# A change to a kernel

A Trainium2 kernel in raw Bass. Each change is traced through the code before it is run; then its result is given, and at the end why.

## The inputs

From the reference program:

~~~python
D_MODEL = 1024
BATCH = 1
SEQ = 1024
DEPTH = 1
D_MIX = D_MODEL
RWKV_HEAD = 64
RWKV_HEADS = 8
RWKV_WIDTH = RWKV_HEADS * RWKV_HEAD
DECAY_LORA = 64
ICLR_LORA = 64
GATE_LORA = 128
MLA_HEADS = 8
MLA_NOPE = 64
MLA_ROPE = 32
MLA_V = 64
MLA_WIDTH = MLA_HEADS * MLA_V
Q_LORA = 384
KV_LORA = 256
ROPE_BASE = 10000.0
ATTN_BLOCK = 128
D_FF = 4 * D_MODEL
ALPHA = (2 * DEPTH) ** 0.25
BETA = (8 * DEPTH) ** -0.25
LN_EPS = 1e-5
RMS_EPS = 1e-6
GN_EPS = 64e-5
RWKV_SPLITS = [RWKV_WIDTH, RWKV_WIDTH, RWKV_WIDTH, DECAY_LORA, ICLR_LORA, GATE_LORA]
MLA_SPLITS = [Q_LORA, KV_LORA, MLA_ROPE]
RWKV_COLS = sum(RWKV_SPLITS)
MLA_COLS = sum(MLA_SPLITS)
IN_COLS = RWKV_COLS + MLA_COLS
kernel_name = "hymba_rwkv7_mla_deepnorm_layer"
_drawn_inputs = setup_inputs
def setup_inputs(seed: int = 0) -> dict:
    key = jax.random.key(seed)
    ks = jax.random.split(key, 26)
    f32 = jnp.float32
    nrm = lambda k, shape, s: jax.random.normal(k, shape, f32) * s
    L = DEPTH
    x = jax.random.normal(ks[0], (BATCH, SEQ, D_MODEL), f32)
    offset = jax.random.randint(ks[1], (BATCH, 1), 0, 4096, dtype=jnp.int32)
    positions = (offset + jnp.arange(SEQ, dtype=jnp.int32)[None, :]).astype(jnp.int32)
    return {
        "x": x,
        "positions": positions,
        "w_in": nrm(ks[2], (L, D_MODEL, IN_COLS), D_MODEL ** -0.5),
        "shift_mu": jax.random.uniform(ks[3], (L, RWKV_COLS), f32),
        "decay_w0": jax.random.uniform(ks[4], (L, RWKV_WIDTH), f32, -5.0, 1.0),
        "decay_w2": nrm(ks[5], (L, DECAY_LORA, RWKV_WIDTH), 0.1),
        "iclr_a0": nrm(ks[6], (L, RWKV_WIDTH), 0.5),
        "iclr_a2": nrm(ks[7], (L, ICLR_LORA, RWKV_WIDTH), 0.1),
        "gate_g2": nrm(ks[8], (L, GATE_LORA, RWKV_WIDTH), GATE_LORA ** -0.5),
        "k_k": 0.85 + nrm(ks[9], (L, RWKV_WIDTH), 0.05),
        "k_a": 1.0 + nrm(ks[10], (L, RWKV_WIDTH), 0.05),
        "r_k": nrm(ks[11], (L, RWKV_HEADS, RWKV_HEAD), 0.1),
        "lnx_g": 1.0 + nrm(ks[12], (L, RWKV_WIDTH), 0.1),
        "lnx_b": nrm(ks[13], (L, RWKV_WIDTH), 0.01),
        "q_norm_g": 1.0 + nrm(ks[14], (L, Q_LORA), 0.1),
        "w_uq": nrm(ks[15], (L, Q_LORA, MLA_HEADS * (MLA_NOPE + MLA_ROPE)), Q_LORA ** -0.5),
        "kv_norm_g": 1.0 + nrm(ks[16], (L, KV_LORA), 0.1),
        "w_ukv": nrm(ks[17], (L, KV_LORA, MLA_HEADS * (MLA_NOPE + MLA_V)), KV_LORA ** -0.5),
        "w_out": nrm(ks[18], (L, D_MIX, D_MODEL), BETA * D_MIX ** -0.5),
        "ln1_g": 1.0 + nrm(ks[19], (L, D_MODEL), 0.1),
        "ln1_b": nrm(ks[20], (L, D_MODEL), 0.01),
        "w_ffn1": nrm(ks[21], (L, D_MODEL, D_FF), D_MODEL ** -0.5),
        "w_ffn2": nrm(ks[22], (L, D_FF, D_MODEL), BETA * D_FF ** -0.5),
        "ln2_g": 1.0 + nrm(ks[23], (L, D_MODEL), 0.1),
        "ln2_b": nrm(ks[24], (L, D_MODEL), 0.01),
    }
def setup_inputs(seed=0):
    import zlib
    import numpy as np
    out = dict(_drawn_inputs(seed))
    spreads = {}
    factors = {'decay_w2': 5.632,
     'k_k': 61.592,
     'k_a': 17.667,
     'lnx_g': 8.275,
     'lnx_b': 64.0,
     'q_norm_g': 8.0,
     'kv_norm_g': 7.917,
     'ln1_b': 5.671,
     'ln2_b': 5.711}
    for name, (base, spread) in spreads.items():
        noise = np.random.default_rng([zlib.crc32(name.encode()), seed]).standard_normal(out[name].shape)
        drawn = base * np.exp(spread * noise) if base else spread * noise
        out[name] = __import__('jax').numpy.asarray(drawn.astype(out[name].dtype))
    for name, factor in factors.items():
        out[name] = (out[name] * factor).astype(out[name].dtype)
    return out
~~~

## The kernel

This version passes the check below. Parts that the changes do not touch are left out, as marked.

~~~python
from contextlib import ExitStack
import numpy as np
import concourse.bass as bass
from concourse import mybir
ALU = mybir.AluOpType
ACT = mybir.ActivationFunctionType
F32 = mybir.dt.float32
F32R = mybir.dt.float32r
I32 = mybir.dt.int32
AX_X = mybir.AxisListType.X
P = 128
D = 1024
S = 1024
KT = D // P
TT = S // P
HALF = 512
NH = 8
HD = 64
# ... lines 19 to 21 left out
QL, KVL = 384, 256
QLT, KVLT = QL // P, KVL // P
SLABS = 20
T_R, T_K, T_V, T_WA, T_G, T_CQ, T_CKV, T_PE = 0, 4, 8, 12, 13, 14, 17, 19
# ... lines 26 to 51 left out
class Steps:
# ... lines 53 to 61 left out
    def wait(self, n=None):
        self.eng.wait_ge(self.sem, self.base + (self.n if n is None else n))
# ... lines 64 to 72 left out
    def at(self, name, kb, shape, dtype=F32):
        return self.nc.alloc_sbuf_tensor_at(name, shape, dtype, offset=BASE + int(kb * KB))
def sems(nc, ctx, *names):
    return [ctx.enter_context(nc.semaphore(n)) for n in names]
# ... lines 77 to 87 left out
def clear_released(nc):
    numbers = sorted(nc.released_uncleared_semaphores)
# ... lines 90 to 106 left out
def up_product(nc, outs, w, i, lat_hi, lat_lo, tiles):
    cut = slice(i * P, (i + 1) * P)
    for n, c in enumerate(tiles):
        for m, (ww, r) in enumerate(((w[1], lat_hi), (w[1], lat_lo), (w[2], lat_hi))):
            lhs = ww[:, n, :, :].rearrange("p h d -> p (h d)")[:, cut]
            for b, out in enumerate(outs):
                last = nc.tensor.matmul(out, lhs, r[c][:, b * HALF:(b + 1) * HALF], start=n == 0 and m == 0,
                                        stop=n == len(tiles) - 1 and m == 2)
    return last
def input_projection(nc, mem, k, t, x, w_in, positions):
# ... lines 117 to 122 left out
    hT, cols, ident, ps = k.hT, k.cols, k.ident, k.ps
# ... lines 124 to 129 left out
    k.w_key = up_weights(mem, "w_key", 26, 34, [P, KVLT, NH, HD])
    k.w_val = up_weights(mem, "w_val", 86, 82, [P, KVLT, NH, HD])
    k.w_nope_raw = mem.at("w_nope_raw", 76, [P, QLT, NH, HD])
    k.lat_hi = [mem.at(f"latent_hi{c}", kb, [P, S], F32R) for c, kb in enumerate((38, 42, 46, 50, 114))]
    k.lat_lo = [mem.at(f"latent_lo{c}", kb, [P, S], F32R) for c, kb in enumerate((94, 98, 102, 14, 18))]
# ... lines 135 to 162 left out
    LATENTS = ((T_CQ, QLT, C_QG, QL), (T_CKV, KVLT, C_KVG, KVL))
    Z, A_, W, X = 4, 6, 6, 4
# ... lines 165 to 173 left out
    flat = lambda b: ps[:, b:b + 2, :].rearrange("p b n -> p (b n)")
# ... lines 175 to 182 left out
    with ExitStack() as ctx:
# ... lines 184 to 211 left out
        def _(sp):
# ... lines 213 to 223 left out
            for g in range(P // GROUP):
                sp.dma_start(head_rows[GROUP * g:GROUP * (g + 1):GROUP // 2, :], k.d_ones_block[0:P:HD, :]).then_inc(rows_set, 16)
# ... lines 226 to 229 left out
            def slab_leaves(j, n):
                if n >= FIRST_ROT:
                    sp.wait_ge(h_mixed[j], n + 1)
                    slab = 2 * PAIR[n] + j
                    dst = k.r_d[:, slab - T_R, :] if slab < T_K else k.v_d[:, slab - T_V, :]
                    sp.dma_start(dst, rotating[j][:]).then_inc(slab_out[j], 16)
# ... lines 236 to 297 left out
            sp.wait_ge(nope_in, 16 * QLT)
        @block.tensor
        def _(pe):
# ... lines 301 to 418 left out
            pe.wait_ge(latents_lo, QLT + KVLT)
# ... lines 420 to 427 left out
        def _(act):
            A = nc.scalar.activation
            for n in range(2 * KT):
# ... lines 431 to 433 left out
                A(x_hi[:, kt, g * HALF:(g + 1) * HALF], ps[:, bank, :], ACT.Copy).then_inc(xhi_done, 1)
                if n == KT - 1:
                    act.wait_ge(w_in_sem[1], 16)
                    A(w_hi[1][:], w_raw[1][:], ACT.Copy).then_inc(w_whi[1], 1)
            act.wait_ge(keep_done, 1)
            def evict(n, j):
                act.wait_ge(slab_mm[j], n + 1)
                if n > FIRST_ROT:
                    act.wait_ge(slab_out[j], 16 * (n - FIRST_ROT))
                slab = 2 * PAIR[n] + j
                A(place(n, j), flat(2 * j), ACT.Identity, scale=keep[:, slab:slab + 1]).then_inc(h_scaled[j], 1)
            def key_squares(c):
# ... lines 446 to 448 left out
                if c == 2:
                    act.wait_ge(latents_lo, QLT + KVLT)
# ... lines 451 to 458 left out
            def round_latents(cs):
                for c in cs:
                    act.wait_ge(normed, c + 1)
                    A(k.lat_hi[c][:], hT[:, T_CQ + c, :], ACT.Copy).then_inc(latents_hi, 1)
            def rates(c):
                act.wait_ge(z_mm, c + 1)
                if c == 0:
                    act.wait_ge(normed, QLT)
# ... lines 467 to 473 left out
                A(all_of(logw), flat(Z), ACT.Sigmoid, bias=cols[:, C_W0 + c:C_W0 + c + 1]).then_inc(logw_done, 1)
                act.wait_ge(a_mm, c + 1)
                A(all_of(beta[c % 2]), flat(A_), ACT.Sigmoid, bias=cols[:, C_A0 + c:C_A0 + c + 1]).then_inc(rate_done, 1)
# ... lines 477 to 497 left out
            for n, (tile0, tiles, _, _) in enumerate(LATENTS):
# ... lines 499 to 502 left out
                A(square[:, n:n + tiles, :], hT[:, tile0:tile0 + tiles, :], ACT.Square).then_inc(squared, 1)
            evict(3, 0)
            for n, (_, _, _, width) in enumerate(LATENTS):
                act.wait_ge(sum_mm, n + 1)
                act.wait_ge(init, 2)
                A(root[n][:], flat(4 + 2 * n), ACT.Sqrt, scale=1.0 / width, bias=rms_eps[:]).then_inc(rooted, 1)
# ... lines 509 to 541 left out
            act.wait_ge(up_in, 16 * (QLT + KVLT))
            act.wait_ge(beta_ready, RT)
            for raw, hi, _ in (k.w_rot, k.w_key):
                A(hi[:], raw[:], ACT.Copy).then_inc(up_hi, 1)
            evict(TRIPS - 1, 1)
            act.wait_ge(val_in, 16 * KVLT)
            A(k.w_val[1][:], k.w_val[0][:], ACT.Copy).then_inc(val_hi, 1)
        @block.vector
        def _(dve):
# ... lines 551 to 559 left out
            def mix(j, n):
                dve.wait_ge(h_scaled[j], n + 1)
                slab = 2 * PAIR[n] + j
                dst = place(n, j)[:, 1:S]
                V.scalar_tensor_tensor(dst, flat(2 * j)[:, 0:S - 1], cols[:, C_MU + slab:C_MU + slab + 1], dst,
# ... lines 565 to 590 left out
            def add_squares():
                for j in range(2):
                    dve.wait_ge(h_mixed[j], 3)
                for n, (_, tiles, _, _) in enumerate(LATENTS):
                    dve.wait_ge(squared, n + 1)
                    for c in range(1, tiles):
# ... lines 597 to 599 left out
                        if c < tiles - 1:
# ... lines 601 to 613 left out
            def normalise(n):
                step.wait()
                tile0, tiles, gain, _ = LATENTS[n]
                for c in range(tiles):
# ... lines 618 to 620 left out
            def latent_rest(cs):
                for c in cs:
                    dve.wait_ge(latents_hi, c + 1)
                    V.tensor_tensor(k.lat_lo[c][:], hT[:, T_CQ + c, :], k.lat_hi[c][:].bitcast(F32), ALU.subtract)\
# ... lines 625 to 642 left out
            def keys(c):
                dve.wait_ge(spread, c + 1)
                dve.wait_ge(key_rate, c + 1)
                if c == 0:
                    dve.wait_ge(normed, QLT + KVLT)
# ... lines 648 to 650 left out
                V.scalar_tensor_tensor(all_of(kk), hT[:, T_K + c, :], cols[:, C_KK + c:C_KK + c + 1], flat(W),
# ... lines 652 to 659 left out
            def mask_low(c):
# ... lines 661 to 666 left out
                V.tensor_tensor(low[:], chunked(flat(X)), strict, ALU.mult).then_inc(low_ready, 1)
            def later_rests():
                for n, (raw, hi, lo) in enumerate((k.w_rot, k.w_key)):
# ... lines 670 to 689 left out
            def pair(n, first, second):
                mix(0, n)
                split(0, n + 1)
                first()
# ... lines 694 to 705 left out
            pair(5, lambda: (keys(0), latent_rest(range(QLT))),
                 lambda: (decay_keys(0), latent_rest(range(QLT, QLT + KVLT)), key_norm(1), decay_sum(1)))
# ... lines 708 to 725 left out
def mla(nc, mem, k, t):
    input_projection(nc, mem, k, t, *k.layer_in)
    hT, ident, ones, ps = k.hT, k.ident, k.ones, k.ps
    ym_hi, ym_lo = k.ym_hi, k.ym_lo
    lat_hi, lat_lo = k.lat_hi, k.lat_lo
    SETS = 3
    v_all = mem.at("v_all", 118, [P, TT, NH, HD])
# ... lines 733 to 736 left out
    probs = [mem.at(f"probs{n}", 70 + 2 * n, [P, HALF]) for n in range(3)]
    late_t = (mem.at("late_probs_t_03", 134, [P, 4, HALF]), mem.at("late_probs_t_45", 197, [P, 2, HALF]),
              mem.at("late_probs_t_67", 201, [P, 2, HALF // 2]))
    early_t = (mem.at("early_probs_t_01", 76, [P, 2, HALF]), mem.at("early_probs_t_23", 80, [P, 2, HALF // 2]))
# ... lines 741 to 746 stand in the diff
    outer = mem.at("outer", 30, [P, NB, 256])
    k.own_merge = mem.at("own_merge", 111, [P, 12, CH], I32)
    k.eye = mem.at("eye", 114, [P, CH])
# ... lines 750 to 762 left out
    stage_hi = [mem.at(f"stage_hi{j}", 54 + 8 * j, [P, S], F32R) for j in range(2)]
# ... lines 764 to 777 left out
    nope_d, rope_d, key_d = ([dram(f"{n}_d{j}", [NH * rows, S]) for j in range(2)]
                             for n, rows in (("nope", HD), ("rope", ROPE), ("kn", HD)))
# ... lines 780 to 783 left out
    PAIRS = ((4, 5), (6, 7), (2, 3))
    flat = lambda pair, rows=slice(0, P): ps[rows, pair[0]:pair[0] + 2, :].rearrange("p b n -> p (b n)")
    lo64, hi64, pe32, sw32 = slice(0, 64), slice(64, 128), slice(64, 96), slice(96, 128)
# ... lines 787 to 796 stand in the diff
    BANK_T, BANK_Y = 4, 6
    QUERY = lambda i: TT - 1 - i
    blocks_of = lambda i, u: QUERY(i) + 1 if i >= TT // 2 else (4 if u == 2 * i else QUERY(i) - 3)
    group_of = lambda i: LATER if i < TT // 2 else EARLIER
    def landing(i, u):
# ... lines 802 to 804 left out
        elif u == 2 * i:
# ... lines 806 to 808 left out
        return [(tile[:, 0:n, at * P:(at + 1) * P], first, n) for tile, first, n, at in out if n > 0]
    FRONT = (("rot", 0), ("key", 0), ("value", 0), ("value", 1), ("nope", 0), ("value", 2), ("rot", 1), ("value", 3),
             ("nope", 1), ("key", 1), ("nope", 2))
# ... lines 812 to 818 stand in the diff
        kind, i = name
        j, _ = STAGE[name]
        rows = ROPE if kind == "rope" else HD
        first = HD if kind == "rope" else 0
        heads = range(P // rows * i, P // rows * (i + 1))
        out = []
        for src, sets_, far in ((stage_hi[j], k_hi if kind == "key" else q_hi, 0),
                                (stage_lo[j], k_lo if kind == "key" else q_lo, 1)):
            for a, h in enumerate(heads):
                if h < SETS:
                    out.append((sets_[h][first:first + rows, :], src[rows * a:rows * a + rows, :]))
            left = [a for a, h in enumerate(heads) if h >= SETS]
            if left:
                dst = {"nope": nope_d, "rope": rope_d, "key": key_d}[kind][far]
                at = rows * heads[left[0]]
                n = rows * len(left)
                out.append((dst[at:at + n, :], src[P - n:P, :]))
        return out
    def moved(name):
        j, n = STAGE[name]
        return 16 * sum(len(pieces(x)) - 2 * (i in (1, 2)) for i, x in enumerate(STAGED[:n + 1]) if STAGE[x][0] == j)
# ... lines 840 to 843 left out
    with ExitStack() as ctx:
        solve_in, solve_done, x_out, small_in, first_in = sems(
            nc, ctx, "b_solve_in", "b_solve_done", "b_x_out", "b_small_in", "b_first_in")
        causal_in, key_ready, causal_rr, zeroed, zeros_out, turns_in, reloaded = sems(
# ... lines 848 to 861 stand in the diff
        y_read = sems(nc, ctx, "b_y_read_late", "b_y_read_early")
        y_ready, y_split, y_moved = sems(nc, ctx, "b_y_ready", "b_y_split", "b_y_moved")
        block = ctx.enter_context(nc.Block())
        @block.sync
        def _(sp):
            def turn(i):
                sp.wait_ge(rot_out, i + 1)
                if i:
                    sp.wait_ge(rot_sum, i)
                for a in range(P // 16):
                    src = 16 * (a ^ 1)
                    sp.dma_start(rope_b[16 * a:16 * a + 16, :], rot_raw[src:src + 16, :]).then_inc(turn_in, 16)
            def stage_leaves(name, of, done):
                _, n = STAGE[name]
                sp.wait_ge(staged_hi, n + 1)
                sp.wait_ge(staged_lo, n + 1)
                for dst, src in of(name):
                    dst = dst.bitcast(F32) if dst.dtype == F32R else dst
                    sp.dma_start(dst, src.bitcast(F32)).then_inc(done, 16)
            def leaves(name):
                stage_leaves(name, pieces, stage_out[STAGE[name][0]])
            def load(h):
                z = h % SETS
                for name in (("nope", h // 2), ("key", h // 2), ("rope", h // 4)):
                    sp.wait_ge(stage_out[STAGE[name][0]], moved(name))
                sp.wait_ge(s_done, NU * (h - SETS + 1))
                for n, (q, kk) in enumerate(((q_hi, k_hi), (q_lo, k_lo))):
                    for dst, src in ((q[z][0:HD, :], nope_d[n][HD * h:HD * (h + 1), :]),
                                     (q[z][HD:HD + ROPE, :], rope_d[n][ROPE * h:ROPE * (h + 1), :]),
                                     (kk[z][0:HD, :], key_d[n][HD * h:HD * (h + 1), :])):
                        sp.dma_start(dst.bitcast(F32), src).then_inc(set_in[z], 16)
            turn(0)
            sp.dma_start(causal[:], t["causal"]).then_inc(causal_in, 16)
            leaves(STAGED[0])
            for name in STAGED[1:3]:
                stage_leaves(name, first_pieces, head0_in)
            for name in STAGED[1:3]:
                stage_leaves(name, other_pieces, stage_out[STAGE[name][0]])
            turn(1)
            for name in STAGED[3:5]:
                leaves(name)
            sp.wait_ge(values_taken, RT)
# ... lines 904 to 917 stand in the diff
                if h == 4:
                    for j in range(2):
                        sp.wait_ge(stage_out[j], moved(STAGED[len(STAGED) - 2 + j]))
                    sp.wait_ge(late_made, LATE_ALL)
                    for dst, src in ((hT[:, T_K:T_K + RT, :], k.key_d), (hT[:, T_R:T_R + RT, :], k.r_d),
                                     (k.kk_all[:], k.kk_d)):
                        sp.dma_start(dst, src).then_inc(reloaded, 16)
# ... lines 925 to 934 left out
                if h >= 5:
                    sp.wait_ge(s_done, NU * (h + 1))
                    dst, src = ((k.cum_all, k.cum_d), (k.beta_all, k.beta_d))[h - 5]
                    sp.dma_start(dst[:], src).then_inc(reloaded, 16)
                if h == 6:
                    sp.wait_ge(x_out, 32 * NB)
                    sp.dma_start(k.first_v[:], k.v_d[:, :, 0:CH]).then_inc(first_in, 16)
                    for x, dst in zip((k.inv_t_d, k.inv_d, k.low_d), k.first_tiles):
                        for p in range(2):
                            own = slice(64 * p, 64 * p + 64)
                            sp.dma_start(dst[own, :, :], matrices(x)[:, 0, p].rearrange("c r j -> r c j"))\
                                .then_inc(first_in, 16)
                rows = slice(64 * (h % 2), 64 * (h % 2) + 64)
                if h == 2:
                    sp.wait_ge(zeros_out, 16 * len(clear_parts))
                    sp.wait_ge(late_made, LATE_ALL)
                sp.wait_ge(y_split, 4 * h + 4)
                for c in range(2):
                    for dst, src in ((ym_hi, k.att_hi), (ym_lo, k.att_lo)):
                        sp.dma_start(k.quarters(dst, rows, h // 2, c).bitcast(F32),
                                     src[64 * c:64 * c + 64, :].rearrange("p (a j) -> p a j", a=2).bitcast(F32))\
                            .then_inc(y_moved, 16)
            sp.wait_ge(y_moved, 64 * (NH - 1))
# ... lines 958 to 961 left out
        def _(pe):
            mm = nc.tensor.matmul
            def left(name):
                kind, i = name
                if kind == "value":
                    pe.wait_ge(values_taken, i + 1)
                elif kind == "rot":
                    pe.wait_ge(rot_out, i + 1)
                else:
                    pe.wait_ge(staged_lo, STAGE[name][1] + 1)
            def claim(name):
                at = FRONT.index(name)
                if at >= 3:
                    left(FRONT[at - 3])
                return PAIRS[PLACE[name][0]]
            def queries(i, banks):
                pe.wait_ge(nope_split, 1)
                return up_product(nc, [ps[:, b, :] for b in banks], w_nope, i, lat_hi, lat_lo, range(QLT))
            def rotary(i, banks):
                return up_product(nc, [ps[:, b, :] for b in banks], k.w_rot, i, lat_hi, lat_lo, range(QLT))
            def keys_of(i, banks):
                return up_product(nc, [ps[:, b, :] for b in banks], k.w_key, i, lat_hi, lat_lo, range(QLT, QLT + KVLT))
            def values(i, banks):
                for b in range(2):
                    at = slice((2 * i + b) * P, (2 * i + b + 1) * P)
                    for c in range(KVLT):
                        for n, (r, w) in enumerate(((lat_hi, w_val[1]), (lat_lo, w_val[1]), (lat_hi, w_val[2]))):
                            last = mm(ps[:, banks[b], :], r[QLT + c][:, at],
                                      w[:, c, :, :].rearrange("p h d -> p (h d)"),
                                      start=c == 0 and n == 0, stop=c == KVLT - 1 and n == 2)
                return last
# ... lines 993 to 1005 stand in the diff
                    pe.wait_ge(head0_in, 64)
                elif h < SETS:
                    for name in (("nope", h // 2), ("key", h // 2), ("rope", 0)):
                        pe.wait_ge(stage_out[STAGE[name][0]], moved(name))
                else:
                    pe.wait_ge(set_in[h % SETS], 96 * (h // SETS))
            def scores(h, i):
# ... lines 1013 to 1016 left out
                for u in UNITS[i]:
# ... lines 1018 to 1020 left out
                    elif n == 2:
                        left(FRONT[8])
                    first = 4 * P if i < TT // 2 and u % 2 else 0
                    width = blocks_of(i, u) * P
                    diag = u == UNITS[i][-1]
                    keys, out = slice(first, first + width), ps[:, u % 4, 0:width]
# ... lines 1027 to 1031 left out
            def turn_probs(h, i):
                for u in UNITS[i]:
                    n = NU * h + u
                    pe.wait_ge(exp_done, n + 1)
                    if n >= 2:
                        pe.wait_ge(evicted[u % 2], n // 2)
                    elif n == 0:
                        left(FRONT[9])
                    for j in range(blocks_of(i, u)):
                        last = nc.tensor.transpose(ps[:, BANK_T + u % 2, j * P:(j + 1) * P],
                                                   probs[n % 3][:, j * P:(j + 1) * P], ident[:])
                    last.then_inc(t_done, 1)
            def pv(h, g, kts):
                if kts[0] == 0:
                    for e in range(2):
                        pe.wait_ge(evicted[e], NU // 2 * h + (4, 6)[g])
# ... lines 1048 to 1058 stand in the diff
                        if kt > q0 + 1:
                            continue
                        if g == LATER:
                            src, at = ((late_t[0][:, kt, :], 4) if kt < 4 else (late_t[1][:, kt - 4, :], 4) if kt < 6
                                       else (late_t[2][:, kt - 6, :], 6))
                        else:
                            src, at = (early_t[0][:, kt, :], 0) if kt < 2 else (early_t[1][:, kt - 2, :], 2)
                        lo = max(kt, q0) * P
                        last = mm(ps[64 * c:64 * c + 64, BANK_Y + g, lo - q0 * P:2 * P], v_all[:, kt, h, :],
                                  src[:, lo - at * P:(q0 + 2 - at) * P], start=kt == 0, stop=kt == q0 + 1)
                if kts[-1] == (7, 3)[g]:
                    last.then_inc(pv_done[g], 1)
            def inverse_out(h, g):
                pe.wait_ge(inverse_ready[g], h + 1)
                for c in range(2):
                    last = mm(ps[64 * c:64 * c + 64, BANK_Y + g, 2 * P:4 * P], ones[:, 0:HD],
                              inverse_diag[c][:].rearrange("p j q -> p (j q)"), start=True, stop=True)
                last.then_inc(y_done[g], 1)
            for name in FRONT[EARLY:11]:
                front(name)
            pe.wait_ge(causal_rr, 2)
# ... lines 1080 to 1110 stand in the diff
        def _(act):
            A_ = nc.scalar.activation
            def stage_free(name):
                j, n = STAGE[name]
                if n >= 2:
                    act.wait_ge(stage_out[j], moved(STAGED[n - 2]))
                if n in (3, 4):
                    act.wait_ge(head0_in, 64)
                return j
            def stage_product(name):
                pair, n = PLACE[name]
                j = stage_free(name)
# ... lines 1123 to 1132 stand in the diff
                    stage_free(LATE[h])
                act.wait_ge(late_made, late_count(h, b))
                A_(stage_hi[j][:, halves[b]], ps[:, BANK_Y + b, :], ACT.Copy).then_inc((late_hi, staged_hi)[b], 1)
            def stage_rope(i):
                j = stage_free(("rope", i))
                act.wait_ge(rot_sum, i + 1)
                A_(stage_hi[j][:], rope_a[:], ACT.Copy).then_inc(staged_hi, 1)
            def rotary_out(i):
# ... lines 1141 to 1143 left out
                if i:
                    act.wait_ge(turn_in, P * i)
                    act.wait_ge(rot_sum, i)
                A_(rot_raw[:], flat(PAIRS[pair]), ACT.Copy).then_inc(rot_out, 1)
            def values_out(i):
                pair, n = PLACE[("value", i)]
                act.wait_ge(made[pair], made_by(("value", i)))
                for b in range(2):
                    last = A_(v_all[:, 2 * i + b, :, :].rearrange("p h d -> p (h d)"), ps[:, PAIRS[pair][b], :], ACT.Copy)
                last.then_inc(values_taken, 1)
            def exps_of(h, i):
                act.wait_ge(bias_ready, TT * h + i + 1)
                qt = QUERY(i)
                for m, u in enumerate(UNITS[i]):
                    n = NU * h + u
                    if n >= 3:
                        act.wait_ge(t_done, n - 2)
                    width = blocks_of(i, u) * P
                    A_(probs[n % 3][:, 0:width], ps[:, u % 4, 0:width], ACT.Exp, bias=bias[:, qt:qt + 1], scale=SCALE,
# ... lines 1163 to 1176 stand in the diff
                    act.wait_ge(y_ready, 2 * h)
                else:
                    act.wait_ge(rot_sum, 2)
                A_(k.att_q[g][:], ps[:, BANK_Y + g, :], ACT.Copy).then_inc(y_read[g], 1)
            def sweep(h):
                for i in range(TT):
# ... lines 1183 to 1198 stand in the diff
                        A_(k.first_decay[:], k.cum_all[:, :, 0:CH], ACT.Exp, scale=-EXP_M05)
                        A_(k.first_undecay[:], k.cum_all[:, :, 0:CH], ACT.Exp, scale=EXP_M05).then_inc(first_exps, 1)
            rotary_out(0)
            for i, table in enumerate((cos4, sin4)):
                act.dma_start(table[:], k.trig_d[i]).then_inc(turns_in, 16)
            A_(w_nope[1][:], w_nope[0][:], ACT.Copy).then_inc(nope_hi, 1)
            stage_product(("key", 0))
            values_out(0)
            values_out(1)
            stage_product(("nope", 0))
            stage_rope(0)
            values_out(2)
            rotary_out(1)
# ... lines 1212 to 1220 stand in the diff
            V = nc.vector
            def rotate(i):
                dve.wait_ge(turns_in, 32)
                dve.wait_ge(rot_out, i + 1)
                V.tensor_tensor(rope_a[:], rot_raw[:], cos4[:], ALU.mult).then_inc(turned, 1)
                dve.wait_ge(turn_in, P * (i + 1))
                V.tensor_tensor(rope_b[:], rope_b[:], sin4[:], ALU.mult).then_inc(turned, 1)
                dve.wait_ge(turned, 2 * i + 2)
                V.tensor_tensor(rope_a[:], rope_a[:], rope_b[:], ALU.add).then_inc(rot_sum, 1)
            def rest(name, banks=None):
                j, n = STAGE[name]
                dve.wait_ge(staged_hi, n + 1)
                src = rope_a[:] if name[0] == "rope" else flat(banks or PAIRS[PLACE[name][0]])
                V.tensor_tensor(stage_lo[j][:], src, stage_hi[j][:].bitcast(F32), ALU.subtract).then_inc(staged_lo, 1)
            def maxima(h, i):
# ... lines 1236 to 1240 left out
                if len(UNITS[i]) == 2:
                    V.tensor_scalar(bias[:, qt:qt + 1], tops[:, 0, qt:qt + 1], tops[:, 1, qt:qt + 1], -SCALE, ALU.max, ALU.mult)\
                        .then_inc(bias_ready, 1)
                else:
# ... lines 1245 to 1258 stand in the diff
                row_sums = sums[:, 0, of]
                if g == LATER:
                    step.mark(V.tensor_tensor(total[:], sums[:, 0, of], sums[:, 1, of], ALU.add))
# ... lines 1262 to 1265 left out
                if h or g == EARLIER:
# ... lines 1267 to 1272 left out
            def rest_late(h, b):
                j, n = STAGE[LATE[h]]
                if b:
                    dve.wait_ge(staged_hi, n + 1)
                else:
                    dve.wait_ge(late_hi, sorted(LATE).index(h) + 1)
                V.tensor_tensor(stage_lo[j][:, halves[b]], ps[:, BANK_Y + b, :], stage_hi[j][:, halves[b]].bitcast(F32),
                                ALU.subtract).then_inc((late_lo, staged_lo)[b], 1)
# ... lines 1281 to 1283 left out
            V.tensor_tensor(w_nope[2][:], w_nope[0][:], w_nope[1][:].bitcast(F32), ALU.subtract).then_inc(nope_split, 1)
            rest(("key", 0))
# ... lines 1286 to 1290 left out
            rest(("nope", 0))
            rest(("rope", 0))
            dve.wait_ge(causal_in, 16)
            V.tensor_copy(causal_r[:], causal[:]).then_inc(causal_rr, 1)
# ... lines 1295 to 1301 stand in the diff
                    if i < TT - 1:
                        maxima(h, i + 1)
                        evict(h, i)
                    else:
# ... lines 1306 to 1318 stand in the diff
            invert(NH - 1, EARLIER)
            dve.wait_ge(first_exps, 1)
            V.tensor_tensor(k.first_rd[:], hT[:, T_R:T_R + RT, 0:CH], k.first_decay[:], ALU.mult)
            V.tensor_tensor(k.first_kd[:], hT[:, T_K:T_K + RT, 0:CH], k.first_undecay[:], ALU.mult)
        @block.gpsimd
        def _(pool):
            G = nc.gpsimd
            def head_leaves(h):
                if h:
                    pool.wait_ge(y_moved, 64 * h)
                for g in range(2):
                    part = slice(HALF // 2, HALF) if g == LATER else slice(0, HALF // 2)
                    y = k.att_q[g]
                    pool.wait_ge(y_read[g], h + 1)
# ... lines 1333 to 1341 left out
            pool.wait_ge(rot_out, 2)
            pool.wait_ge(staged_hi, STAGE[("rope", 0)][1] + 1)
            pool.wait_ge(staged_lo, STAGE[("rope", 0)][1] + 1)
            G.tensor_tensor(rope_a[:], rot_raw[:], cos4[:], ALU.mult).then_inc(turned, 1)
            pool.wait_ge(turn_in, P * 2)
            G.tensor_tensor(rope_b[:], rope_b[:], sin4[:], ALU.mult).then_inc(turned, 1)
            pool.wait_ge(turned, 4)
            G.tensor_tensor(rope_a[:], rope_a[:], rope_b[:], ALU.add).then_inc(rot_sum, 1)
            step = k.pool_steps.on(pool)
            def solve_steps(js):
                for j in js:
# ... lines 1353 to 1357 left out
                    rest = solve[:, :, 0:j, j + 1:SB]
                    step.mark(G.tensor_tensor(rest, rest, part, ALU.add))
                    step.wait()
            for h in range(NH - 1):
                head_leaves(h)
                if h == 0:
                    pool.wait_ge(solve_in, 16 * NB)
                    pool.wait_ge(rot_sum, 2)
                if h < 4:
                    solve_steps(range(SOLVE_FROM[h], SOLVE_FROM[h + 1], -1))
                if h == 4:
# ... lines 1369 to 1371 left out
                    pool.wait_ge(late_made, LATE_ALL)
                    for c in range(NB):
                        G.tensor_copy(solved[c][:], solve[:, c, :, :].rearrange("p a b -> p b a")).then_inc(solve_done, 1)
SB = 32
# ... lines 1376 to 1380 left out
def rwkv_chunks(nc, mem, k):
    ident, ps = k.ident, k.ps
    hT, cum, kk_all, beta, mask, merge = k.hT, k.cum_all, k.kk_all, k.beta_all, k.mask, k.own_merge
    at = [118.0]
# ... lines 1385 to 1400 left out
    inv_t, inv, low_t = ([first] + new(name, tile, copies=2)
                         for first, name in zip(k.first_tiles, ("inverse_t", "inverse", "low_t")))
# ... lines 1403 to 1414 left out
    B, K, A_, R = 0, 1, 0, 1
# ... lines 1416 to 1420 left out
    with ExitStack() as ctx:
# ... lines 1422 to 1433 left out
        def _(sp):
# ... lines 1435 to 1438 left out
            for m in range(1, NC_):
# ... lines 1440 to 1445 left out
                for x, dst in ((k.inv_t_d, inv_t), (k.inv_d, inv), (k.low_d, low_t)):
                    for p in range(2):
                        sp.dma_start(dst[m % 3][own[p], :, :], matrices(x)[:, m, p].rearrange("c r j -> r c j"))\
# ... lines 1449 to 1455 left out
        def _(pe):
            mm = nc.tensor.matmul
            def rhs_step(n):
# ... lines 1459 to 1464 left out
                for c in range(RT):
                    for p in range(2):
                        mm(ps[own[p], B_RY, cols(c)], ks[q][own[p], c, A_, :], v_tok[q][own[p], c, :],
# ... lines 1468 to 1505 left out
            def scores_step(m):
# ... lines 1507 to 1511 left out
                for c in range(RT):
                    for p in range(2):
                        mm(ps[own[p], B_KS, cols(2 * c + A_)], kd[q][own[p], c, :], kk_all[own[p], c, now(m)],
# ... lines 1515 to 1583 left out
        def _(act):
# ... lines 1585 to 1591 left out
            def product_out(n):
# ... lines 1593 to 1595 left out
                A(prod[:], view(B_T1), ACT.Copy).then_inc(t1_out, 1)
            def u_step(n):
# ... lines 1598 to 1600 left out
                A(u[:], view(B_SA), ACT.Copy).then_inc(sa_ready, 1)
            def y_leave(n):
                act.wait_ge(y_mm, n + 1)
                A(y_all[:, :, now(n)], view(B_RY, at=Y0), ACT.Copy).then_inc(y_out, 1)
            def tokens_step(m):
# ... lines 1606 to 1608 left out
                A(v_tok[m % 2][:], view(B_V), ACT.Copy).then_inc(v_ready, 1)
                A(bk_tok[m % 2][:].rearrange("p a c n -> p (a c) n"), view(B_BKT, 2 * RT), ACT.Copy)\
                    .then_inc(tok_ready, 1)
            A(k.att_q[0][:], ps[:, B_BKT, :], ACT.Copy).then_inc(late_left, 1)
# ... lines 1613 to 1628 left out
        def _(dve):
# ... lines 1630 to 1683 left out
            V.tensor_scalar(centre[:], k.eye[:], -1.0 / HD, None, ALU.add).then_inc(centred, 1)
# ... lines 1685 to 1725 left out
def mix_ffn(nc, mem, k, t, out):
    ps, x1, ident = k.ps, k.x1, k.ident
# ... lines 1728 to 1730 left out
    LO, HI = slice(0, HALF), slice(HALF, S)
# ... lines 1732 to 1774 left out
    def quarters(kb, i, first=0):
# ... lines 1776 to 1828 left out
    STAGE = ((190, 194, 198, 202), (174, 178, 182, 70), (6, 10, 14, 18), (22, 26, 30, 34), (38, 42, 46, 50), (74, 78, 82, 86))
# ... lines 1830 to 1857 left out
    with ExitStack() as ctx:
# ... lines 1859 to 1888 left out
        def _(sp):
# ... lines 1890 to 1915 left out
            def load2(q):
# ... lines 1917 to 1925 left out
                dst = slot[:, p, :, :] if i == 0 and p >= 2 else stage[r]["b_raw"][:]
                sp.dma_start(dst, src).then_inc(stage_in[r], 16)
# ... lines 1928 to 2209 left out
        def _(act):
# ... lines 2211 to 2226 left out
            def gn_roots(h):
                act.wait_ge(var_mm, h + 1)
                A(scale[h][:], ps[:, VAR_BANK, :], ACT.Sqrt, scale=1.0 / HD, bias=gn_eps[:]).then_inc(gn_root, 1)
# ... lines 2230 to 2272 left out
            def high_t(n, kt):
                made = {1: t1_made, 2: t2_made, 3: t3_made, 4: t4_made}[n]
                src = {1: b12_raw[:, kt, :], 2: xt_raw[:, kt, :], 3: t3_raw[:, kt, :], 4: xt_raw[:, HK + kt, :]}[n]
                dst = x_hi[:, kt, HI] if n == 1 else t_hi[n][:, kt, :]
                act.wait_ge(made, kt + 1)
                A(dst, src, COPY).then_inc(t_split[n][0], 1)
# ... lines 2279 to 2308 left out
            def high2(q):
# ... lines 2310 to 2313 left out
                if i in COMBINED:
                    act.wait_ge(combined, COMBINED.index(i) * NP + p + 1)
# ... lines 2316 to 2340 left out
            def root2(tt):
                act.wait_ge(var2, LAST_TILES.index(tt) + 1)
                A(sd2[:, tt:tt + 1], mean_var2[:, tt, 1:2], ACT.Sqrt, bias=eps[:]).then_inc(root2_done, 1)
            def keep(i):
                dst = (p1_all, p5_all)[i]
                act.wait_ge(step_mm, NP * (i + 1))
                for h in range(2):
                    A(dst[:, 2 * h:2 * h + 2, :], banks(PAIR_BANK[i][h], 2), COPY).then_inc(copied2, 1)
# ... lines 2349 to 2359 left out
        def _(dve):
# ... lines 2361 to 2510 left out
            def added(u, name, dst, part):
                dve.wait_ge(prod, prods(u, name))
                V.tensor_tensor(dst, ps[:, bank_of(u, name), :], part, ALU.add).then_inc(sums_c, 1)
# ... lines 2514 to 2601 left out
            def finish(tt, cuts):
                dve.wait_ge(root2_done, LAST_TILES.index(tt) + 1)
# ... lines 2604 to 2638 left out
        def _(pool):
# ... lines 2640 to 2675 left out
            def hidden_sums(u):
# ... lines 2677 to 2682 left out
                for name, ready, a, b, dst, op in (("s1", 2, h12, h22, s1, ALU.add), ("s3", 3, h11, h12, s3, ALU.subtract),
# ... lines 2684 to 2689 left out
                    G.tensor_tensor(dst, a, b, op).then_inc(sums_h, 1)
# ... lines 2691 to 2700 left out
            def combine(q):
# ... lines 2702 to 2710 left out
                dst, a, b = {1: (at, s, at), 2: (at, s, at), 3: (s, at, s), 4: (s, s, at)}[i]
                G.tensor_tensor(dst, a, b, ALU.subtract).then_inc(combined, 1)
            def add(i):
                first, kept, ready = {3: (4, (p5_all,), (based, 0)), 5: (0, (u2_all, p5_all), (read2, 6))}[i]
# ... lines 2715 to 2729 left out
    mem = Memory(nc)
# ... lines 2731 to 2766 left out
        k.ps = ctx.enter_context(nc.psum_tensor("banks", [P, 8, HALF], F32))
# ... lines 2768 to 2775 left out
def lay_out(i):
# ... lines 2777 to 2780 left out
    last = np.concatenate([np.zeros((D, HD), np.float32), pe, pe[:, swap]], axis=1)
# ... lines 2782 to 2788 left out
    rotary[HD:, 0] = np.tile(freq, 4)
# ... lines 2790 to 2825 left out
~~~

## The check

Each version is built for the chip and then run in the instruction-level simulator with its race detector on. The run must end, and the outputs must be finite and agree with the reference within bounds. A version can fail by a data race, a semaphore race, a deadlock, NaN or inf, wrong values, a read of memory that it has not written, or a refusal by the build. The simulator fills memory that was never written with NaN and refuses most reads of bytes that still belong to an earlier tile.

## Change 1, to the kernel above

~~~diff
--- before.py
+++ after.py
@@ -741,6 +741,7 @@
     inverse_diag = [mem.at(f"inverse_sums_diagonal{c}", kb, [P, 2, P]) for c, kb in enumerate((110, 190))]
     w_nope = (k.w_nope_raw, mem.at("w_nope_hi", 197, [P, QLT, NH, HD], F32R),
               mem.at("w_nope_lo", 106, [P, QLT, NH, HD], F32R))
+    w_last = mem.at("w_nope_last_hi", 76, [P, QLT, 2, HD], F32R)
     w_val = k.w_val
     solve = mem.at("solve", 82, [P, NB, SB, SB])
     solved = [mem.at(f"solved{c}", kb, [P, SB, SB]) for c, kb in enumerate((18, 34))]
@@ -787,10 +788,10 @@
     halves = [slice(b * HALF, (b + 1) * HALF) for b in range(2)]
     k.quarters = lambda x, rows, tile, c: x[rows, tile, :].rearrange("p (a c j) -> p a c j", a=2, c=2)[:, :, c, :]
     SOLVE_FROM = (SB - 2, 20, 15, 10, 0)
-    LATE = {1: ("key", 2), 3: ("key", 3)}
-    LAST_QUERY = ("nope", 3)
-    late_count = lambda h, b: 2 * sorted(LATE).index(h) + b + 2
-    LATE_ALL = 1 + 2 * len(LATE)
+    LATE = {0: ("nope", 3), 1: ("key", 2), 3: ("key", 3)}
+    late_count = lambda h, b: 2 * sorted(LATE).index(h) + b + 1
+    LATE_ALL = 2 * len(LATE)
+    LATE_STEPS = {2: 0, 6: 1}
     UNITS = [(2 * i, 2 * i + 1) if i < TT // 2 else (i + TT // 2,) for i in range(TT)]
     NU = 12
     LATER, EARLIER = 0, 1
@@ -812,7 +813,7 @@
     EARLY = 2
     PLACE = {name: (n % 3, n // 3) for n, name in enumerate(FRONT)}
     made_by = lambda name: PLACE[name][1] + (PLACE[name][0] >= EARLY)
-    STAGED = (("key", 0), ("nope", 0), ("rope", 0), ("nope", 1), ("key", 1), ("nope", 2), LAST_QUERY,
+    STAGED = (("key", 0), ("nope", 0), ("rope", 0), ("nope", 1), ("key", 1), ("nope", 2), LATE[0],
               ("rope", 1), LATE[1], LATE[3])
     STAGE = {name: (n % 2, n) for n, name in enumerate(STAGED)}
     def pieces(name):
@@ -848,14 +849,14 @@
             nc, ctx, "b_causal_in", "b_key_ready", "b_causal_r", "b_zeroed", "b_zeros_out", "b_turns_in", "b_reloaded")
         nope_hi, nope_split = sems(nc, ctx, "b_nope_hi", "b_nope_split")
         made = sems(nc, ctx, "b_made0", "b_made1", "b_made2")
-        late_made, rot_out, turn_in, turned, rot_sum, staged_hi, staged_lo, values_taken, late_hi, late_lo = sems(
+        late_made, rot_out, turn_in, turned, rot_sum, staged_hi, staged_lo, values_taken, late_hi, late_lo, last_hi = sems(
             nc, ctx, "b_late_made", "b_rot_out", "b_turn_in", "b_turned", "b_rot_sum", "b_staged_hi", "b_staged_lo",
-            "b_values_taken", "b_late_hi", "b_late_lo")
+            "b_values_taken", "b_late_hi", "b_late_lo", "b_last_hi")
         stage_out = sems(nc, ctx, "b_stage_out0", "b_stage_out1")
         set_in = sems(nc, ctx, "b_set_in0", "b_set_in1", "b_set_in2")
         bias_ready, first_exps, head0_in = sems(nc, ctx, "b_bias_ready", "b_first_exps", "b_head0_in")
         s_done, exp_done, t_done = sems(nc, ctx, "b_s_done", "b_exp_done", "b_t_done")
-        evicted = sems(nc, ctx, "b_evicted_act", "b_evicted_dve")
+        evicted = sems(nc, ctx, "b_evicted_dve", "b_evicted_act")
         inverse_ready = sems(nc, ctx, "b_inverse_late", "b_inverse_early")
         pv_done = sems(nc, ctx, "b_pv_late", "b_pv_early")
         y_done = sems(nc, ctx, "b_y_late", "b_y_early")
@@ -904,14 +905,14 @@
             for c in range(NB):
                 sp.dma_start(solve[:, c, :, :], blocks(k.low_d, c)).then_inc(solve_in, 16)
             leaves(FRONT[-1])
-            leaves(LAST_QUERY)
+            leaves(LATE[0])
             sp.wait_ge(zeroed, 1)
             for part in clear_parts:
                 sp.dma_start(part, zeros[0:part.shape[0], :]).then_inc(zeros_out, 16)
             for h in range(NH - 1):
                 if h == 1:
                     leaves(("rope", 1))
-                if h in LATE:
+                if h and h in LATE:
                     leaves(LATE[h])
                 if h + SETS < NH:
                     load(h + SETS)
@@ -993,13 +994,16 @@
             PRODUCT = {"nope": queries, "rot": rotary, "key": keys_of, "value": values}
             def front(name):
                 PRODUCT[name[0]](name[1], claim(name)).then_inc(made[PLACE[name][0]], 1)
-            def last_query():
-                left(FRONT[10])
-                queries(LAST_QUERY[1], (BANK_Y, BANK_Y + 1)).then_inc(late_made, 1)
             def late_half(h, b):
-                pe.wait_ge(y_read[b], h)
-                up_product(nc, [ps[:, BANK_Y + b, :]], k.w_key, LATE[h][1], [x[:, halves[b]] for x in lat_hi],
-                           [x[:, halves[b]] for x in lat_lo], range(QLT, QLT + KVLT)).then_inc(late_made, 1)
+                if h:
+                    pe.wait_ge(y_read[b], h)
+                    w, i, tiles = k.w_key, LATE[h][1], range(QLT, QLT + KVLT)
+                else:
+                    left(FRONT[10])
+                    pe.wait_ge(last_hi, 1)
+                    w, i, tiles = (None, w_last, w_nope[2][:, :, 2 * LATE[h][1]:2 * LATE[h][1] + 2, :]), 0, range(QLT)
+                up_product(nc, [ps[:, BANK_Y + b, :]], w, i, [x[:, halves[b]] for x in lat_hi],
+                           [x[:, halves[b]] for x in lat_lo], tiles).then_inc(late_made, 1)
             def set_ready(h):
                 if h == 0:
                     pe.wait_ge(stage_out[0], moved(STAGED[0]))
@@ -1048,11 +1052,9 @@
                     if h in LATE and g == LATER:
                         pe.wait_ge(late_lo, sorted(LATE).index(h) + 1)
                     elif h in LATE:
-                        pe.wait_ge(staged_lo, STAGE[LATE[h]][1] + 1)
-                    elif h:
+                        left(LATE[h])
+                    else:
                         pe.wait_ge(y_read[g], h)
-                    else:
-                        left(LAST_QUERY)
                 for kt in kts:
                     for c in range(2):
                         q0 = (4, 0)[g] + 2 * c
@@ -1080,31 +1082,24 @@
             pe.wait_ge(key_ready, 1)
             scores(0, 0)
             scores(0, 1)
-            last_query()
-            EARLY_KTS = {0: (0,), 1: (1,), 2: (2, 3)}
-            LATE_KTS = {4: (0, 1), 5: (2, 3), 6: (4, 5), 7: (6, 7)}
+            LATE_KTS = {5: (0, 1, 2, 3), 7: (4, 5, 6, 7)}
             for h in range(NH):
                 for i in range(TT):
                     if 0 < i < TT - 1 or h and i == 0:
                         scores(h, i + 1)
                     elif i and h < NH - 1:
                         scores(h + 1, 0)
-                    if i == 4:
-                        turn_probs(h, i)
-                    if h and i in EARLY_KTS:
-                        pv(h - 1, EARLIER, EARLY_KTS[i])
-                        if i == 2:
-                            inverse_out(h - 1, EARLIER)
+                    if h and i == 3:
+                        pv(h - 1, EARLIER, (0, 1, 2, 3))
+                    if h and i == 4:
+                        inverse_out(h - 1, EARLIER)
                     if i in LATE_KTS:
                         pv(h, LATER, LATE_KTS[i])
                         if i == TT - 1:
                             inverse_out(h, LATER)
-                    if i != 4:
-                        turn_probs(h, i)
-                    if h in LATE and i == 1:
-                        late_half(h, 0)
-                    if h in LATE and i == 4:
-                        late_half(h, 1)
+                    turn_probs(h, i)
+                    if h in LATE and i in LATE_STEPS:
+                        late_half(h, LATE_STEPS[i])
             pv(NH - 1, EARLIER, (0, 1, 2, 3))
             inverse_out(NH - 1, EARLIER)
         @block.scalar
@@ -1123,10 +1118,6 @@
                 if made_by(name):
                     act.wait_ge(made[pair], made_by(name))
                 A_(stage_hi[j][:], flat(PAIRS[pair]), ACT.Copy).then_inc(staged_hi, 1)
-            def stage_last_query():
-                j = stage_free(LAST_QUERY)
-                act.wait_ge(late_made, 1)
-                A_(stage_hi[j][:], flat((BANK_Y, BANK_Y + 1)), ACT.Copy).then_inc(staged_hi, 1)
             def stage_late(h, b):
                 j = STAGE[LATE[h]][0]
                 if b == 0:
@@ -1163,14 +1154,14 @@
                        accum_out=sums[:, m, qt:qt + 1]).then_inc(exp_done, 1)
             def evict(h, i):
                 for u in UNITS[i]:
-                    if u % 2:
+                    if u % 2 == 0:
                         continue
                     act.wait_ge(t_done, NU * h + u + 1)
                     if h:
                         act.wait_ge(pv_done[group_of(i)], h)
                     for dst, first, n in landing(i, u):
-                        last = A_(dst, ps[:, BANK_T, first * P:(first + n) * P].rearrange("p (n q) -> p n q", n=n), ACT.Copy)
-                    last.then_inc(evicted[0], 1)
+                        last = A_(dst, ps[:, BANK_T + 1, first * P:(first + n) * P].rearrange("p (n q) -> p n q", n=n), ACT.Copy)
+                    last.then_inc(evicted[1], 1)
             def y_out(h, g):
                 act.wait_ge(y_done[g], h + 1)
                 if h:
@@ -1183,16 +1174,18 @@
                     exps_of(h, i)
                     if i:
                         evict(h, i - 1)
-                    if h == 0 and i == 2:
-                        stage_last_query()
+                    elif h:
+                        evict(h - 1, TT - 1)
+                    if h == 0 and i == 1:
+                        stage_product(FRONT[10])
                     if h and i == 0:
                         y_out(h - 1, LATER)
-                    if h and i == 3:
+                    if h and i == 5:
                         y_out(h - 1, EARLIER)
                     if h == 1 and i == 1:
                         stage_rope(1)
-                    if h in LATE and i in (2, 5):
-                        stage_late(h, i // 5)
+                    if h in LATE and i - 1 in LATE_STEPS:
+                        stage_late(h, LATE_STEPS[i - 1])
                     if h == NH - 1 and i == 6:
                         act.wait_ge(reloaded, 16 * 5)
                         act.wait_ge(x_out, 32 * NB)
@@ -1212,9 +1205,11 @@
             values_out(3)
             stage_product(("nope", 1))
             stage_product(("key", 1))
-            stage_product(FRONT[10])
+            act.wait_ge(nope_split, 1)
+            A_(w_last[:], w_nope[1][:, :, 2 * LATE[0][1]:2 * LATE[0][1] + 2, :], ACT.Copy).then_inc(last_hi, 1)
             for h in range(NH):
                 sweep(h)
+            evict(NH - 1, TT - 1)
         @block.vector
         def _(dve):
             step = k.dve_steps.on(dve)
@@ -1245,14 +1240,14 @@
                     V.tensor_scalar(bias[:, qt:qt + 1], tops[:, 0, qt:qt + 1], -SCALE, None, ALU.mult).then_inc(bias_ready, 1)
             def evict(h, i):
                 for u in UNITS[i]:
-                    if u % 2 == 0:
+                    if u % 2:
                         continue
                     dve.wait_ge(t_done, NU * h + u + 1)
                     if h:
                         dve.wait_ge(pv_done[group_of(i)], h)
                     for dst, first, n in landing(i, u):
-                        last = V.tensor_copy(dst, ps[:, BANK_T + 1, first * P:(first + n) * P].rearrange("p (n q) -> p n q", n=n))
-                    last.then_inc(evicted[1], 1)
+                        last = V.tensor_copy(dst, ps[:, BANK_T, first * P:(first + n) * P].rearrange("p (n q) -> p n q", n=n))
+                    last.then_inc(evicted[0], 1)
             def invert(h, g):
                 of = slice(4, 8) if g == LATER else slice(0, 4)
                 dve.wait_ge(exp_done, NU * h + (8, 12)[g])
@@ -1295,7 +1290,6 @@
             V.tensor_copy(ident_r[:], ident[:]).then_inc(causal_rr, 1)
             rest(("nope", 1))
             rest(("key", 1))
-            rest(("nope", 2))
             maxima(0, 0)
             for h in range(NH):
                 for i in range(TT):
@@ -1306,13 +1300,13 @@
                         if h < NH - 1:
                             maxima(h + 1, 0)
                         evict(h, i)
-                    if h == 0 and i == 2:
-                        rest(LAST_QUERY, (BANK_Y, BANK_Y + 1))
+                    if h == 0 and i == 1:
+                        rest(FRONT[10])
                     if h == 1 and i == 1:
                         rest(("rope", 1))
-                    if h in LATE and i in (2, 5):
-                        rest_late(h, i // 5)
-                    if h and i == 1:
+                    if h in LATE and i - 1 in LATE_STEPS:
+                        rest_late(h, LATE_STEPS[i - 1])
+                    if h and i == 3:
                         invert(h - 1, EARLIER)
                     if i == 6:
                         invert(h, LATER)
~~~

### Trace

1. Hunks in the diff's order.
- `w_last`: new SBUF tensor at 76 KB, `[P, 3, 2, 64]` F32R, 1536 bytes per partition.
- `LATE` gains `0: ("nope", 3)`; `late_count` and `LATE_ALL` (5 to 6) change; `LATE_STEPS = {2: 0, 6: 1}` is new.
- `STAGED` uses `LATE[0]`, which is the same name in the same place.
- New semaphore `last_hi`; the `evicted` names swap.
- SP: `leaves(LATE[0])`, and `if h and h in LATE`.
- PE: `last_query` goes, `late_half` gains an h = 0 branch reading `w_last` and `w_nope[2]` into banks 6 and 7; pv's bank waits are reordered.
- PE loop: new steps for pv, `inverse_out`, `late_half`; `turn_probs` comes after them.
- ACT: `stage_last_query` goes; `evict` takes odd units from bank 5; `stage_product(FRONT[10])` moves to h 0, i 1; `w_last` is written before the sweeps; a final evict is added.
- DVE: `evict` takes even units from bank 4; the rests and `invert` move.

2. Semaphore counts. `late_count(0,0)` = 1, `(0,1)` = 2, `(1,0)` = 3, `(3,1)` = 6. Six `late_half` calls each increment `late_made` once, so `LATE_ALL` = 6 is reachable. `late_hi` and `late_lo` use `sorted(LATE).index(h) + 1`, which is 1, 2, 3 for h = 0, 1, 3. The second halves raise `staged_hi` and `staged_lo`. For h 0 this is stage index 6, the seventh increment. The six before it are key0, nope0, rope0, nope1, key1 and nope2, with nope2 at i = 1. The order matches; closed.

3. Can nope2's move deadlock? `FRONT[10]` has `PLACE` (1, 3), banks 6 and 7. ACT stages it in sweep(0) at i = 1, and DVE runs `rest(FRONT[10])` at i = 1. PE first meets `left(FRONT[10])`, `staged_lo >= 6`, in `late_half(0, 0)` at i = 2, after `turn_probs(0, 2)`. ACT at i = 1 needs scores(0, 1), issued before the head loop, and evict(0, 0) needs `turn_probs(0, 0)`. `stage_free` for n = 5 needs leaves of nope1, which SP issues in its prologue. None of these needs PE past i = 2; no cycle.

4. The eviction swap. Unit u goes to bank `BANK_T + u % 2`. DVE takes even u from bank 4 and raises `evicted[0]`; ACT takes odd u from bank 5 and raises `evicted[1]`. PE waits `evicted[u % 2] >= n // 2`: for n = 10, `evicted[0] >= 5` covers u = 8; for n = 11, `evicted[1] >= 5` covers u = 9. For n = 13, `evicted[1] >= 6` needs u = 11, which ACT evicts in sweep(1) at i = 0 after exps_of(1, 0). That exp does not need n = 13's transpose. Consistent.

5. pv's banks. At h 0, i 5, pv(0, LATER) writes bank 6 and waits `late_lo >= 1`, raised by `rest_late(0, 0)` at DVE i = 3. Its probabilities wait asks for four evictions of each parity, units 0 to 7, all by i = 4. pv(0, EARLIER) at h 1, i 3 waits `left(LATE[0])`, seven. For h = 2 the `else` waits `y_read[g] >= 2`. y_out(0, EARLIER) at ACT h 1, i 5 follows inverse_out(0, EARLIER) at PE h 1, i 4, which follows invert at DVE i 3. The orders line up.

6. Writing `w_last`. It covers 76.0 to 77.5 KB, inside `w_nope_raw` (76 to 82 KB). ACT waits `nope_split >= 1`, so DVE's subtraction has read the raw weights, and ACT's own read for `w_nope[1]` preceded that (DVE waits on it through `nope_hi` or its product). The source `w_nope[1]` was written on ACT, and DVE's `nope_split` op read it, so its write is complete. PE waits `last_hi >= 1`. The first contents are sound. The operand slices are contiguous: two heads, 128 columns.

7. Who else writes 76.0 to 77.5 KB? `early_probs_t_01` is at 76 KB, `[P, 2, 512]` F32: 76 to 80 KB. pv reads `early_t[0][:, kt, :]` with column base 0, so query tile q sits in columns 128q to 128q+127. Row kt = 0 is 76 to 78 KB:
- q 3: 77.5 to 78 KB;
- q 2: 77.0 to 77.5 KB;
- q 1: 76.5 to 77.0 KB;
- q 0: 76.0 to 76.5 KB.
`QUERY(i) = 7 - i`, so i = 4 writes q 3 (clear of `w_last`), i = 5 writes q 2, i = 6 writes q 1, i = 7 writes q 0. The `landing` lines are partly left out, but pv(0, EARLIER) reads kt 0 at these columns, so evict must place them there. `w_last` chunk n = 2 is bytes 1024 to 1535, exactly the q 2 block.

8. When is `w_last` read last? `late_half(0, 0)` runs at i = 2, before any EARLIER eviction. `late_half(0, 1)` runs at i = 6, since `LATE_STEPS[6]` = 1, after `turn_probs(0, 6)`. Its `up_product` reads all three chunks of `w_last`.

9. Does anything hold evict(0, 5) until then? Unit 9 is odd, so ACT does it, in sweep(0) at i = 6, straight after exps_of(0, 6). It waits `t_done >= 10`, raised by `turn_probs(0, 5)` at PE i = 5. The `pv_done` wait is under `if h`, so it is skipped for h = 0. Nothing in it names `late_made` or `staged_lo`. ACT reaches `stage_late(0, 1)`, with `late_made >= 2`, only at i = 7. So ACT writes 77.0 to 77.5 KB while PE goes on to the i = 6 products.

10. Is the opposite order enforced? Before `late_half(0, 1)` PE has waited `exp_done >= 11`, which ACT raises before evict(0, 5), and `evicted[0] >= 5`, which is unit 8. `evicted[1] >= 5` is asked for only at n = 11. Neither order is set by printed waits. Likewise DVE's evict(0, 6), unit 10, waits `t_done >= 11`, raised just before `late_half(0, 1)`, and writes 76.5 to 77.0 KB, chunk 1, with no wait on the product. The engines are independent and, as the Trainium skill's architecture page says, synchronise only through semaphores.

11. Forecast. The counts, eviction parity and banks close. The second half of head 0's late product reads `w_last` at step 6, while the first head's early probabilities from steps 5 and 6 land on the same bytes unordered. The race detector should report it on every schedule; the wrong weights that would also follow rank behind it.

Verdict before the run: it fails with a data race (chance of passing: 4 in 100).

### Result

The version read memory that it had not written, or went out of bounds.

~~~text
RuntimeError: Attempt to read data for sbuf tensor w_nope_last_hi_2232 (id: 124) accessed memory that's potentially conflicting with
  - early_probs_t_01_2226 (line 74, 
~~~

## Trying a fix

Steps 7 to 9 found it: `w_nope_last_hi` is read after `early_probs_t_01` claims its bytes; the message is cut there. Head 0's second half must precede step 4. Separately, `invert(h - 1, EARLIER)` must precede `maxima(h, 4)`, which releases the exp overwriting `sums` column 3.

~~~diff
--- before.py
+++ after.py
@@ -792,5 +792,5 @@
     late_count = lambda h, b: 2 * sorted(LATE).index(h) + b + 1
     LATE_ALL = 2 * len(LATE)
-    LATE_STEPS = {2: 0, 6: 1}
+    LATE_STEPS = {h: {2: 0, (6 if h else 3): 1} for h in LATE}
     UNITS = [(2 * i, 2 * i + 1) if i < TT // 2 else (i + TT // 2,) for i in range(TT)]
     NU = 12
@@ -1099,6 +1099,6 @@
                             inverse_out(h, LATER)
                     turn_probs(h, i)
-                    if h in LATE and i in LATE_STEPS:
-                        late_half(h, LATE_STEPS[i])
+                    if h in LATE and i in LATE_STEPS[h]:
+                        late_half(h, LATE_STEPS[h][i])
             pv(NH - 1, EARLIER, (0, 1, 2, 3))
             inverse_out(NH - 1, EARLIER)
@@ -1185,6 +1185,6 @@
                     if h == 1 and i == 1:
                         stage_rope(1)
-                    if h in LATE and i - 1 in LATE_STEPS:
-                        stage_late(h, LATE_STEPS[i - 1])
+                    if h in LATE and i - 1 in LATE_STEPS[h]:
+                        stage_late(h, LATE_STEPS[h][i - 1])
                     if h == NH - 1 and i == 6:
                         act.wait_ge(reloaded, 16 * 5)
@@ -1305,7 +1305,7 @@
                     if h == 1 and i == 1:
                         rest(("rope", 1))
-                    if h in LATE and i - 1 in LATE_STEPS:
-                        rest_late(h, LATE_STEPS[i - 1])
-                    if h and i == 3:
+                    if h in LATE and i - 1 in LATE_STEPS[h]:
+                        rest_late(h, LATE_STEPS[h][i - 1])
+                    if h and i == 2:
                         invert(h - 1, EARLIER)
                     if i == 6:
~~~

`late_half(0, 1)` now precedes `turn_probs(0, 4)`, so the `t_done` waits put every early eviction after the last read of `w_last`. Counts stay: six products, with staging and rests one step later. `invert` at step 2 precedes `maxima(h, 4)`, so the `bias_ready` wait protects `sums`. The risk is a left-out tile on `w_nope[2]` or a latent before step 3, or another order in left-out lines; passing is the likelier outcome. Chance of passing: 77 in 100.

The patched version passed the check.

The pass confirms that no early eviction now meets the read of `w_last`; the patched version was not run on a chip. This cures the fault and gives up head 0's second product at step 6. "must precede step 4" is too strict: by the columns that `pv` reads, `evict(0, 4)` writes `early_probs_t_01` from 77.5 KB, so a product after `turn_probs(0, 4)` and before `turn_probs(0, 5)` would also keep `w_last` clear. The `landing` lines are left out, and no run tried that place. No run tested the `invert` hunk alone, so it is not proven.

## Why change 1 failed

The rule that decides the failed run comes from the task's check: most reads of bytes that now belong to another tile are refused. Before the change, `last_query()` read its weights ahead of the head loop, so PE's `t_done` increments ordered every early eviction after that read. The engine whose write landed first is likely ACT, through `evict(0, 5)`; the message names tensors, not instructions.

The `sums` order rests on a second rule, by reading alone: a `bias_ready` increment does not order DVE work issued after it. At the old place, i = 1, `invert(h - 1, EARLIER)` came ahead of `maxima(h, 4)`. At i = 3 it came behind, so ACT's `accum_out` to `sums[:, 0, 3:4]` could overtake its read.

A chip could give wrong results from either: the Trainium skill's architecture page calls unsynchronised access to the same memory a real hazard, and probabilities could replace weights.

The trace in hindsight. Steps 7 to 10 found the tensors, bytes and missing order correctly. Step 11 went wrong in choosing how the check would speak: "The race detector should report it on every schedule". It ranked only wrong weights behind the race report, although the stated check also refuses most reads of bytes that belong to another tile. PE had unit 10's transposes to do, then six matmuls on chunks 0 and 1 before the first read of chunk 2. A write before that read was therefore likely.

Step 5 placed `invert` at DVE i = 3 and closed with "The orders line up". It followed PE's `inverse_out` and not the next writer of `sums`, which `maxima(h, 4)` had already released. The failed run did not report that pair.

Step 6 followed `w_last` but no step followed `w_nope[2]`, read at the same late point. Its heads 6 and 7 of the last chunk lie at 111.5 to 112 KB, inside `own_merge`, which starts at 111 KB and whose writer is not printed. The patched version reads them at i = 3 and passed, but the order that protects them rests on lines left out.

Step 1 says of the PE loop that `turn_probs` "comes after them". That holds for `pv` and `inverse_out` but not for `late_half`, which follows `turn_probs(h, i)`; step 8 has that order right.

To carry over. When a product is moved later and its operand shares an address with a later tensor, compare its last read with the waits of every writer of the shared bytes. If the write can land before the read, this simulator may report a foreign read rather than a race. When a reader is moved later, check also which increment, now ahead of it, releases the next writer.
